# A change to a kernel

A Trainium2 kernel in raw Bass. Each change is traced through the code before it is run; then its result is given, and at the end why.

## The inputs

From the reference program:

~~~python
D_MODEL = 1024
BATCH = 1
SEQ = 256
DEPTH = 2
GRID_W = 64
MEM_LEN = 256
HEAD_DIM = 64
Q_BLOCK = 128
ROPE_THETA = 10000.0
LN_EPS = 1e-5
RMS_EPS = 1e-6
NA_HEADS = 4
NA_ROWS = 8
NA_COLS = 16
GQA_HEADS = 8
GQA_KV_HEADS = 2
GQA_GROUP = GQA_HEADS // GQA_KV_HEADS
MLA_HEADS = 4
MLA_Q_RANK = 256
MLA_KV_RANK = 128
MLA_NOPE = 64
MLA_ROPE = 32
MLA_V = 64
N_BRANCH = 3
A_WIDTH = NA_HEADS * HEAD_DIM
B_WIDTH = GQA_HEADS * HEAD_DIM
C_WIDTH = MLA_HEADS * MLA_V
IN_SPLITS = (A_WIDTH, A_WIDTH, A_WIDTH,
             B_WIDTH, GQA_KV_HEADS * HEAD_DIM, GQA_KV_HEADS * HEAD_DIM,
             MLA_Q_RANK, MLA_KV_RANK, MLA_ROPE,
             N_BRANCH * D_MODEL)
IN_COLS = sum(IN_SPLITS)
MEM_HEADS = 4
MEM_HEAD_DIM = D_MODEL // MEM_HEADS
D_FF = ((8 * D_MODEL // 3 + 127) // 128) * 128
N_EXPERTS = 8
TOP_K = 2
N_DENSE = (DEPTH + 1) // 2
N_MOE = DEPTH // 2
ALPHA = (2 * DEPTH) ** 0.25
BETA = (8 * DEPTH) ** -0.25
ATT_HEADS = D_MODEL // HEAD_DIM
MAX_REACH = 2048
def setup_inputs(seed=0):
    out = dict(first_inputs(seed))
    for name, value in second_inputs(seed + 1).items():
        if name != "x":
            out[name + "_2"] = value
    return out
def setup_inputs(seed=0):
    import zlib
    import numpy as np
    out = dict(_drawn_inputs(seed))
    spreads = {}
    factors = {'na_rpb': 2.83,
     'gqa_q_norm': 8.0,
     'gqa_k_norm': 8.0,
     'mla_q_norm': 4.377,
     'mla_kv_norm': 3.814,
     'ssm_a_re_2': 200.0,
     'ssm_glu_b_2': 8.0,
     'ssm_a_im_2': 30.76,
     'ssm_log_dt_2': 34.648,
     'ssm_b_re_2': 42.792,
     'ssm_b_im_2': 42.856,
     'ssm_c_re_2': 43.44,
     'ssm_c_im_2': 42.568}
    for name, (base, spread) in spreads.items():
        noise = np.random.default_rng([zlib.crc32(name.encode()), seed]).standard_normal(out[name].shape)
        drawn = base * np.exp(spread * noise) if base else spread * noise
        out[name] = jnp.asarray(drawn.astype(out[name].dtype))
    for name, factor in factors.items():
        out[name] = (out[name] * factor).astype(out[name].dtype)
    return out
~~~

## The kernel

This version passes the check below. Parts that the changes do not touch are left out, as marked.

~~~python
import itertools
from contextlib import ExitStack, contextmanager
import numpy as np
import concourse.bass as bass
from concourse import mybir
ALU = mybir.AluOpType
ACT = mybir.ActivationFunctionType
F32 = mybir.dt.float32
U32 = mybir.dt.uint32
AX = mybir.AxisListType
P = 128
T = 256
NT = T // P
D = 1024
KD = D // P
DEPTH = 2
GRID_W = 64
# ... lines 18 to 21 left out
NA_HEADS, NA_COLS = 4, 16
# ... lines 23 to 26 left out
D_FF = ((8 * D // 3 + 127) // 128) * 128
KF = D_FF // P
N_EXPERTS = 8
# ... lines 30 to 33 left out
Z_WIDTHS = [512, 512, 416, 512] + [512] * 6
# ... lines 35 to 43 left out
EVEN_IN, EVEN_OUT = 5120, 1536
# ... lines 45 to 52 left out
SLOT = 4096
NSLOT, ALL_SLOTS = 6, 5
HID_CHUNKS = D_FF // 256
DOWN_GROUPS = [3, 3, 3, 3, 2, 2, 2, 2, 2]
QUAD = 32
N_GROUPS, GROUP, PASSES = 2, 4, 3
LIGHT, FEW = 2 * QUAD, 3 * QUAD
SLOTS, PUT_BLOCKS = 2 * P + 2 * QUAD, 4
PASS_SLOT = (0, 2 * P, P)
PASS_HID = (0, 512, 256)
HID_ROW = 640
# ... lines 64 to 70 stand in the diff
SUM_CHUNKS = (1, 3, 5, 7)
SUM_STEP = 2
UNREAD_CHUNKS = [(0, 9)] + [(1, c) for c in range(2, HID_CHUNKS, 2)]
DOWN_TURNS = (((0, 1, 2),), ((0, 1), (2,)))
C_ID, C_COSB, C_SINB, C_COSC, C_SINC, C_COS2, C_SIN2, C_MASK = 0, 128, 192, 256, 288, 320, 336, 352
C_TIME, C_IOTA8 = 736, 992
# ... lines 77 to 80 left out
def few_slot(first, i):
    return (first + FEW_FIRST + i) % NSLOT
# ... lines 83 to 96 left out
        self.eng, self.sems = eng, sems
# ... lines 98 to 102 left out
    def at(self, name, count):
        return self.sems(name), self.value(name, count)
    def next(self, name, k=1):
        self.seen[name] = self.seen.get(name, 0) + k
        return self.at(name, self.seen[name])
# ... lines 108 to 111 left out
        before = dict(self.seen)
# ... lines 113 to 123 left out
    def __init__(self, name, n, views, filled="banks_filled", uses=0):
        self.name, self.n, self.views, self.filled = name, n, views, filled
        self.next, self.uses = 0, [uses] * n
        self.order = list(range(n))
    def emptied(self, b):
        return f"{self.name}{b}_emptied"
def program(nc, d, out, stop=None):
    ctx = ExitStack()
    with ctx:
        def sb(name, shape, dt=F32):
            return ctx.enter_context(nc.sbuf_tensor(name, shape, dt))
        sem_table = {}
        def sems(name):
# ... lines 137 to 151 stand in the diff
        stats = sb("stats", [P, NT, 2, 6])
        first_columns = sb("first_columns", [P, 2, KD])
# ... lines 154 to 156 left out
        smax = sb("smax", [P, 2, NT])
# ... lines 158 to 164 left out
        gate = sb("gate", [P, NT, N_EXPERTS + 1])
        tmp8 = sb("tmp8", [P, NT, N_EXPERTS])
        chosen = sb("chosen", [P, NT, N_EXPERTS])
        place = sb("place", [P, NT, N_EXPERTS + 1])
        most = sb("most", [P, 1])
        count_key = sb("count_key", [P, N_EXPERTS])
        ranked = sb("ranked", [P, N_EXPERTS])
        order_i = sb("order_i", [P, N_EXPERTS], U32)
        over_second = sb("over_second", [P, NT, N_EXPERTS])
        order_f = sb("order_f", [P, N_EXPERTS])
# ... lines 175 to 182 stand in the diff
        e_min = sb("e_min", [P, 2, 2, NT])
        e_sum = sb("e_sum", [P, 2, 2, NT])
        e_rec = sb("e_rec", [P, 2, 2, NT])
        pool_scale = sb("pool_scale", [P, POOL_W // P])
        headT = att[:, 0:4096]
        yT = att[:, 4096:6144].rearrange("p (k t) -> p k t", t=T)
# ... lines 189 to 230 left out
        few_hid = few_hid_flat.rearrange("p (b n) -> p b n", b=2)
        h_rows = att[:, 0:2048].rearrange("p (t n) -> p t n", t=NT)
        few_T = [[att[:, 2048 + k * SLOTS:2048 + (k + 1) * SLOTS] for k in range(KD)],
# ... lines 234 to 243 left out
        few_silu = head_gain[:, :].rearrange("p (b n) -> p b n", n=256)
# ... lines 245 to 299 left out
        pairs = Banks("pair", 2, pair_mem)
# ... lines 301 to 303 left out
        jobs, tiles_used = {}, [0]
        ended_in = {}
        block = ctx.enter_context(nc.Block())
# ... lines 307 to 312 stand in the diff
            return STAGES.index(stage) < n_stages
        PER_EXPERT = {"all_filled": HID_CHUNKS * 2 + 2, "all_pair0_emptied": 7, "all_pair1_emptied": 6,
                      "all_bank0_emptied": 3, "all_bank1_emptied": 3, "all_bank2_emptied": 3, "all_bank3_emptied": 2,
                      "silu_done": HID_CHUNKS}
        for s in range(ALL_SLOTS):
            PER_EXPERT[f"all{s}_landed"] = 16 * 4
# ... lines 319 to 322 left out
        IN_FEW_STEPS = {"picks_ready": NT * (N_GROUPS - 1), "gated_ready": N_GROUPS - 1, "few_silu_done": N_GROUPS * HID_CHUNKS * PASSES,
                        "last_half_ready": 1, "hidden_turned": N_GROUPS * HID_CHUNKS}
        @block.tensor
        def _(pe):
            L = Line(pe, sems)
# ... lines 328 to 333 stand in the diff
                ins = pe.matmul(o, lhsT, rhs, **flags)
                if slot_owed[0] is not None:
                    ins.then_inc(sems(slot_owed[0]), 1)
                    slot_owed[0] = None
                return ins
# ... lines 339 to 356 left out
            def end_late(ins, name):
                ring, b, _, use = jobs[name]
                filled["banks_filled"] += 1
                jobs[name] = (ring, b, filled["banks_filled"], use)
                end(ins)
            def end(ins, ring=banks):
                ins.then_inc(sems(ring.filled), 1)
            def emptied(name):
                ring, b, _, use = jobs[name]
                return L.at(ring.emptied(b), use)
# ... lines 367 to 390 left out
            def few_fill(loads=1):
                n = few_tiles[0]
                few_tiles[0] += 1
                s = few_slot(tiles_used[0], n)
                few_taken[s] += loads
                pe.wait_ge(*L.at(f"few{s}_landed", 16 * few_taken[s]))
                return s
            def few_pair(shared=False):
                if shared:
                    s = few_fill(2)
                    return [(s, 0), (s, SLOT // 2)]
                return [(few_fill(), 0), (few_fill(), 0)]
# ... lines 403 to 408 left out
            def product(name, lhsT, k_tiles, widths, group):
                tiles = weight_tiles(k_tiles, widths, group)
# ... lines 411 to 429 left out
            def entry(name, tname, src, widths, ready, in_halves=False):
                ahead, tiles, rows = {}, {}, set()
# ... lines 432 to 513 left out
            def heads(name, specs, filler=iter(()), steps=2, before=lambda i: None, behind=lambda i: None):
                n = len(specs)
                for i in range(n + 2):
                    filling[0] = (name, min(i, n - 1))
                    before(i)
                    if i < n:
                        qk, v, width, natural = specs[i]
# ... lines 521 to 537 left out
                    if i >= 2:
                        m = i - 2
                        qk, v, width, natural = specs[m]
# ... lines 541 to 829 left out
            def dense_ffn(name, tname):
                assert tiles_used[0] == first_ffn_tile
                outs, tiles = [], []
# ... lines 833 to 895 left out
            def first_accumulators(name):
                first = begin(pairs, (name, "A"), late=True)
# ... lines 898 to 908 left out
            def seven_rows(name, rows, sums, tokens_of, ready, each_row, last_sum=None):
                early, later = begin(pairs, (name, "A"), late=True), begin(pairs, (name, "B"), late=True)
# ... lines 911 to 1044 left out
            def few_up_pass(g, c, q, o, pair):
                for k in range(KD):
                    if c == 0 and q == 0:
                        pe.wait_ge(*emptied(("few_T", g, k)))
                    for j in range(4):
                        s, at = pair[owner(q, j)]
                        tile = weights[:, s, at + 512 * k:at + 512 * k + 512]
                        out, flow = o[QUAD * j:QUAD * j + QUAD, :], tile
                        if q == 1:
                            out = out[:, 0:256].rearrange("p (a n) -> p a n", a=2)
                            flow = tile.rearrange("p (a h n) -> p a h n", a=2, h=2)[:, :, j // 2, :]
                        ins = mm(out, few_T[g][k][:, quad_columns(q, j)], flow, start=(k == 0), stop=(k == KD - 1))
                        yield k == KD - 1, j, ins
# ... lines 1058 to 1073 left out
            def few_pass(q, steps, pair, name=None):
                (a, _), (b, _) = pair
                for last, j, ins in steps:
                    if last and a != b and (q, j) in ((1, 2), (2, 1)):
                        ins.then_inc(sems(f"few{a}_used"), 1)
                if name:
                    end_late(ins, name)
                if q and name:
# ... lines 1082 to 1095 stand in the diff
                        few_gather(1, c - 1)
                    if q == 1 and (g, c) == (0, PUT_CHUNK):
# ... lines 1098 to 1108 left out
            def few_down(g, passes):
# ... lines 1110 to 1114 left out
                for n, nk in enumerate(few_steps(g, passes)):
                    final = k0 + nk == KF
                    pe.wait_ge(*L.at("hidden_turned", HID_CHUNKS * g + (k0 + nk + 1) // 2))
                    for q in passes:
                        if q != 1:
                            pair = few_pair(shared=nk * D < SLOT)
# ... lines 1121 to 1179 left out
            def moe():
# ... lines 1181 to 1189 left out
                mm(o[:, 0:8], upper, chosen[:, 0, :], start=True, stop=True)
                mm(o[:, 8:16], ones, chosen[:, 0, :], start=True, stop=False)
# ... lines 1192 to 1201 stand in the diff
                after, L.seen = L.seen, seen
                with pe.Else():
                    for s in range(ALL_SLOTS):
                        pe.sem_inc(sems(f"all{s}_used"), 1)
                    for ring, used in zip((pairs, banks), uses):
                        for i in range(ring.n):
                            pe.wait_ge(*L.at(ring.emptied(i), used[i]))
# ... lines 1209 to 1212 left out
                    for s in range(NSLOT):
                        pe.sem_inc(sems(f"few{s}_used"), few_uses(tiles_used[0], s))
# ... lines 1215 to 1218 left out
            def ffn(l):
                if l == 0:
                    dense_ffn(("ffn", 0), ("hT", "ffn", l))
                else:
                    pe.wait_ge(*L.next("router_landed", 16))
                    o = begin(pairs, ("router", l), late=True)
                    for t in range(NT):
# ... lines 1226 to 1228 left out
                        for k in range(KD):
                            if k % 4 == 0:
                                pe.wait_ge(*emptied((("hT", "ffn", l), t, k // 4)))
# ... lines 1232 to 1235 left out
            def even():
# ... lines 1237 to 1387 left out
                tiles = []
# ... lines 1389 to 1408 left out
            def odd():
# ... lines 1410 to 1431 left out
                for c in range(2):
                    both, third = begin(pairs, ("do", c), late=True), begin(banks, ("do", c, "third"), late=True)
                    first, second, last = both[:, 0, :], both[:, 1, :], begin(banks, ("do", c, "last"), late=True)
# ... lines 1435 to 1490 left out
        def consumer(L):
            def filled(name):
                return L.at(jobs[name][0].filled, jobs[name][2])
            def bank(name):
                ring, b, _, _ = jobs[name]
                return ring.views[b], sems(ring.emptied(b))
            def emptied(name):
                ring, b, _, use = jobs[name]
                return L.at(ring.emptied(b), use)
            return filled, bank, emptied
# ... lines 1501 to 1503 left out
        def _(ve):
            L = Line(ve, sems)
            filled, bank, emptied = consumer(L)
            norms = [0]
            def link(ins):
                ins.then_inc(sems("vector_step"), 1)
                ve.wait_ge(*L.next("vector_step"))
# ... lines 1511 to 1532 left out
            def norm_slot():
                s = norms[0] % 2
                norms[0] += 1
                ve.wait_ge(*L.next(f"norm_par{s}_landed", 16))
                return norm_par[:, s, 0, :], norm_par[:, s, 1, :]
# ... lines 1538 to 1559 left out
                      .then_inc(sems("normed"), 1)
                else:
                    ve.scalar_tensor_tensor(h[:, t, :], h[:, t, :], rstd[:, t, 0:1], b, ALU.mult, ALU.add)\
                      .then_inc(sems("normed"), 1)
# ... lines 1564 to 1574 left out
                      .then_inc(sems("normed"), 1)
# ... lines 1576 to 1591 left out
                                        ALU.mult, ALU.mult).then_inc(sems("normed"), 1)
# ... lines 1593 to 1614 left out
            def mixer(l):
# ... lines 1616 to 1826 left out
                rows = hT[:, :, :].rearrange("p (r x) t -> p r x t", x=2)
# ... lines 1828 to 1852 left out
            def cross(l):
                memory = big_flat[:, 0:2048].rearrange("p (t n) -> p t n", t=NT)
                base = (first_ffn_tile + HID_CHUNKS + len(FEW_DOWN) if l else 0) + first_mem_tile
# ... lines 1856 to 1900 left out
                weight_sums(base + 6, xo_sums, 3)
                for m in range(1, MEM_HEADS):
                    store((name, "value", m), m)
# ... lines 1904 to 1909 stand in the diff
                ve.wait_ge(*emptied(("router", 1)))
                for t in range(NT):
                    ins = ve.max(top[:, t, :], logit[:, t, :])
                link(ins)
                for t in range(NT):
                    ins = ve.tensor_scalar(over_second[:, t, :], logit[:, t, :], top[:, t, 1:2], None, ALU.is_ge)
# ... lines 1916 to 1931 left out
                link(ve.memset(gate[:, :, 8:9], 0.0))
                ve.wait_ge(*filled(("counts",)))
                o, free = bank(("counts",))
# ... lines 1935 to 1941 stand in the diff
                ve.wait_ge(*filled(("places",)))
# ... lines 1943 to 1949 stand in the diff
                ranked_columns(place, rank_place)
                ve.wait_ge(*L.next("count_ready"))
# ... lines 1952 to 1969 left out
            def picks(g):
                for t in range(NT):
                    at = rank_place[:, t, :].rearrange("p (x g y) -> p g x y", x=2, g=2)[:, g, :, :]
                    first, third = pick[:, t, 0:2 * P], pick[:, t, 2 * P:SLOTS]
# ... lines 1974 to 1977 left out
                    ve.tensor_tensor(third.rearrange("p (y n) -> p y n", y=2),
                                     bc(const[:, C_TIME + 1 + LIGHT:C_TIME + 1 + FEW], 1, [P, 2, QUAD]),
                                     bc(at[:, 0, :], 2, [P, 2, QUAD]), ALU.is_equal).then_inc(sems("picks_ready"), 1)
                ve.wait_ge(*L.next("picks_ready", NT))
            def gated_picks(g):
                for t in range(NT):
# ... lines 1984 to 1988 left out
                    for copy_of in range(2):
                        own = 2 * P + (P + LIGHT) * copy_of
                        other = 2 * P + LIGHT + LIGHT * copy_of
                        o = gated[g][:, t, own:own + LIGHT].rearrange("p (y n) -> p y n", y=2)
                        ve.memset(gated[g][:, t, other:other + LIGHT], 0.0)
# ... lines 1994 to 2009 stand in the diff
                        ins = ve.transpose(dst, src)
                return ins
            def few_gathered(g, k):
                copy(("few_T", g, k), few_T[g][k], lambda o: o[:, 0:SLOTS])
# ... lines 2014 to 2016 left out
            def few_group(g):
                if g == 0:
                    few_put(0)
                    ve.wait_ge(*emptied(("few_put", 0)))
                    picks(1)
# ... lines 2022 to 2035 stand in the diff
                        if q == 1 and g == 0 and 1 <= c <= KD:
                            few_gathered(1, c - 1)
# ... lines 2038 to 2045 left out
                else:
# ... lines 2047 to 2052 left out
                    ve.tensor_copy(few_y[2][:, 512:D], o[:, 1, :]).then_inc(free, 1)
# ... lines 2054 to 2234 left out
            def rows_added_in_turn(name, par, alpha, halves=False):
                k5, k1 = d_kept
                early, early_free = bank((name, "A"))
# ... lines 2238 to 2268 left out
            def rows_added(name, par, alpha=1.0):
# ... lines 2270 to 2278 left out
                first, second = bank((name, "A"))[0], bank((name, "B"))[0]
# ... lines 2280 to 2306 left out
            def ffn(l):
                if l == 0:
                    ve.wait_ge(*filled((("hT", "ffn", l), 1, 1)))
# ... lines 2310 to 2317 stand in the diff
                            ve.wait_ge(*L.next("norm_par1_landed", 16))
                        pre_row(t, norm_par[:, 1, 0, :])
                    moe(row)
                    row(1)
                    norms[0] += 1
# ... lines 2323 to 2622 left out
        def _(act):
# ... lines 2624 to 2672 left out
            def rows(name, roots=1):
# ... lines 2674 to 2682 left out
            def crossed_chunk(name, c):
# ... lines 2684 to 2687 left out
                def gate(t, ready):
# ... lines 2689 to 2727 left out
            def mixer(l):
# ... lines 2729 to 2747 left out
                def keep(x, label):
                    gate = ("g", l, x)
# ... lines 2750 to 2851 left out
            for l in range(DEPTH):
# ... lines 2853 to 2871 left out
                if on(f"ffn{l}"):
# ... lines 2873 to 2877 left out
                    else:
# ... lines 2879 to 2881 left out
                        largest = act.value_load(most_i[0:1, 0:1], min_val=0, max_val=2 * KEY * T)
                        with act.If(largest > KEY * FEW):
                            with L.loop(N_EXPERTS, PER_EXPERT):
                                ffn_body(("ffn", l))
                        with act.Else():
                            for g in range(N_GROUPS):
                                for c in range(HID_CHUNKS):
# ... lines 2889 to 2896 stand in the diff
                act.wait_ge(*L.next("biases_set"))
                time = const[:, C_TIME:C_TIME + T]
                def turns(b):
# ... lines 2900 to 2904 left out
                    act.activation(S, C, ACT.Identity, bias=bias_values[:, 0:1]).then_inc(sems("turns_ready"), 1)
# ... lines 2906 to 2924 left out
                for t in range(NT):
                    row_root(t)
                    act.wait_ge(*L.at("normed", NT * 6 + 1 + 2 * t))
# ... lines 2928 to 2957 left out
                for f in range(4):
                    ins = act.activation(e_sig[:, f, :], o[:, f // 2, f % 2 * T:(f % 2 + 1) * T], ACT.Sigmoid,
                                         bias=ssm_cols[:, 1, f:f + 1])
# ... lines 2961 to 2984 left out
            if on("odd"):
                def opened(c):
                    g = odd_T[:, 4 * c:4 * c + 4, :]
                    act.activation(g, g, ACT.Silu).then_inc(sems("pool_gates_open"), 1)
                tiles = [("dz", 2), ("dz", 3)] + [("dgT", c) for c in range(4)]
                for i, name in enumerate(tiles):
                    if i:
                        act.wait_ge(*emptied(tiles[i - 1]))
# ... lines 2993 to 2995 left out
                act.wait_ge(*emptied(tiles[-1]))
# ... lines 2997 to 3010 left out
                act.activation(rstd[:, 1, 0:1], rstd[:, 1, 2:3], ACT.Sqrt, scale=1.0 / D, bias=rstd[:, 1, 1:2])\
                   .then_inc(sems("root_ready"), 1)
        @block.gpsimd
# ... lines 3014 to 3026 stand in the diff
                    gp.wait_ge(*L.at("rows_embedded", 1))
                    gp.wait_ge(*L.at("normed", NT * (n - 1) + (n == 8)))
                gp.dma_start(norm_par[:, n % 2, :, :].rearrange("p a n -> p (a n)"),
                             d["norms"][n:n + 1, :].to_broadcast([P, 2 * D])).then_inc(sems(f"norm_par{n % 2}_landed"), 16)
            gp.wait_ge(*L.next("const_landed", 16))
            gp.dma_start(router_w[:, :, :], d["router"].rearrange("p (k n) -> p k n", n=N_EXPERTS))\
              .then_inc(sems("router_landed"), 16)
            gp.dma_start(ssm_par[:, :, :], d["ssm_par"].rearrange("p (c j) -> p c j", c=3))\
              .then_inc(sems("ssm_par_landed"), 16)
            for l in range(DEPTH):
                if on(f"mix{l}"):
                    if l:
                        gp.wait_ge(*L.at("normed", NT * 2))
# ... lines 3040 to 3047 stand in the diff
                        for hh in range(2):
                            gp.dma_start(bias[:, hh, :, :], d["bias"][l, 2 * m + hh].rearrange("p (t k) -> p t k", t=NT))\
                              .then_inc(sems(f"bias{hh}_landed"), 16)
                if on(f"mem{l}"):
# ... lines 3052 to 3068 stand in the diff
                    gp.wait_ge(*L.next("pool_step"))
                def rotate(t):
                    for name in ("eq", "ek"):
                        for c in range(2):
                            gp.wait_ge(*emptied((name, c, t)))
# ... lines 3074 to 3083 left out
                    gp.tensor_tensor(x2, x2, t2, ALU.add).then_inc(sems("e_rotated"), 1)
                    gp.wait_ge(*L.next("e_rotated"))
                for b in range(SSM_TILES // 2):
                    S, C = sinT[:, b % 2, :, :], cosT[:, b % 2, :, :]
                    gp.wait_ge(*L.next("scans_ready"))
                    if b >= 2:
                        gp.wait_ge(*L.next("states_used"))
                    gp.tensor_tensor(ta, C, scanned[:, 1, :, :], ALU.mult)
                    gp.tensor_tensor(tb, S, scanned[:, 0, :, :], ALU.mult).then_inc(sems("pool_step"), 1)
                    gp.wait_ge(*L.next("pool_step"))
                    gp.tensor_tensor(ssm_state[b % 2][:, 1, :, :], ta, tb, ALU.add).then_inc(sems("im_ready"), 1)
                    gp.wait_ge(*L.next("im_ready"))
                    if b in (5, 6):
                        rotate(b - 5)
            if on("odd"):
# ... lines 3099 to 3108 stand in the diff
                i = n[0]
                n[0] += 1
                s = i % NSLOT
                if s in lent:
                    sp.wait_ge(*L.at(f"few{s}_used", lent.pop(s)))
                into(s, i // NSLOT, src, width)
            def load_all(i, src, width):
                s = i % ALL_SLOTS
                sp.wait_ge(*L.at(f"all{s}_used", i // ALL_SLOTS + 1))
                sp.dma_start(weights[:, s, 0:width], src).then_inc(sems(f"all{s}_landed"), 16)
            def into(s, before, src, width):
                if before:
                    sp.wait_ge(*L.at(f"slot{s}_used", before))
                sp.dma_start(weights[:, s, 0:width], src).then_inc(sems(f"slot{s}_landed"), 16)
# ... lines 3123 to 3132 left out
            def few_loads(first):
                taken = [0] * NSLOT
                fill = 0
                for g in range(N_GROUPS):
                    mine = [2 * g, 2 * g + 1, 4 + 2 * g, 5 + 2 * g]
                    parts = [("moe_up", 4096 * c, 4096, pair) for c in range(HID_CHUNKS) for pair in range(2)]
                    for passes in DOWN_TURNS[g]:
                        steps = few_steps(g, passes)
# ... lines 3141 to 3150 stand in the diff
                                if taken[s]:
                                    sp.wait_ge(*L.at(f"few{s}_used", taken[s]))
                                else:
                                    sp.wait_ge(*L.at(f"slot{s}_used", sum(j % NSLOT == s for j in range(first))))
                            sp.dma_start(weights[:, s, into:into + width], src).then_inc(sems(f"few{s}_landed"), 16)
                            if width == SLOT or into:
# ... lines 3157 to 3159 left out
            def token_row(t):
                sp.dma_start(h[:, t, :], d["x"][t * P:(t + 1) * P, :]).then_inc(sems(f"x{t}_landed"), 16)
            half = KD // 2 * Z_WIDTHS[0]
            token_row(0)
            sp.dma_start(const[:, C_ID:C_ID + P], d["const"][:, C_ID:C_ID + P]).then_inc(sems("ident_landed"), 16)
            sp.dma_start(weights[:, 0, 0:half], d["w_in"][0][:, 0:half]).then_inc(sems("half_tile_landed"), 16)
# ... lines 3166 to 3168 left out
            sp.dma_start(weights[:, 0, half:2 * half], d["w_in"][0][:, half:2 * half]).then_inc(sems("slot0_landed"), 16)
            n[0] += 1
            for l in range(DEPTH):
                if on(f"mix{l}"):
                    parts = weight_tiles(KD, Z_WIDTHS, KD)
                    for c, _, nk, w, off in parts[:4]:
                        if (l, c) != (0, 0):
                            load(d["w_in"][l][:, off:off + nk * w], nk * w)
                        if (l, c) == (0, 1):
                            sp.dma_start(const[:, P:C_END], d["const"][:, P:C_END]).then_inc(sems("const_landed"), 16)
# ... lines 3179 to 3192 left out
                if on(f"ffn{l}"):
                    if l == 0:
                        for src, width in expert(d["ffn_up"][0], d["ffn_down"][0], FEW_DOWN):
# ... lines 3196 to 3201 stand in the diff
                        sp.wait_ge(*L.next("count_ready"))
                        largest = sp.value_load(most_i[0:1, 0:1], min_val=0, max_val=2 * KEY * T)
# ... lines 3204 to 3209 stand in the diff
                                for i, (src, width) in enumerate(expert(up, down, DOWN_GROUPS)):
                                    load_all(i, src, width)
                        with sp.Else():
                            for _ in loads:
                                pass
                        lent.update((s, few_uses(first, s)) for s in range(NSLOT))
# ... lines 3216 to 3230 left out
            rows = out.rearrange("a (t p) n -> p (a t) n", p=P)
            parts = ((0, 0, D), (1, 0, D // 2), (1, D // 2, D))
            for t, a, z in parts:
                sp.wait_ge(*L.next("rows_done"))
                sp.dma_start(rows[:, t, a:z], h[:, t, a:z]).then_inc(sems("out_stored"), 16)
            sp.wait_ge(sems("out_stored"), 16 * len(parts))
# ... lines 3237 to 3239 left out
    out, at = np.empty((P, k // P * n), w.dtype), 0
    starts = [sum(widths[:c]) for c in range(len(widths))]
    for c, k0, nk, width, off in weight_tiles(k // P, widths, group):
# ... lines 3243 to 3249 left out
def _window_index():
    rows = T // GRID_W
    r, c = np.arange(T) // GRID_W, np.arange(T) % GRID_W
    first = np.clip(c - NA_COLS // 2, 0, GRID_W - NA_COLS)
# ... lines 3254 to 3269 left out
    for at, rot in ((C_COSB, HD), (C_COSC, ROPE_C)):
# ... lines 3271 to 3296 left out
def _layout(i):
# ... lines 3298 to 3301 left out
    norms = [(a["emb_ln_g"], a["emb_ln_b"])]
# ... lines 3303 to 3369 left out
~~~

## The check

Each version is built for the chip and then run in the instruction-level simulator with its race detector on. The run must end, and the outputs must be finite and agree with the reference within bounds. A version can fail by a data race, a semaphore race, a deadlock, NaN or inf, wrong values, a read of memory that it has not written, or a refusal by the build. The simulator fills memory that was never written with NaN and refuses most reads of bytes that still belong to an earlier tile.

## Change 1, to the kernel above

~~~diff
--- before.py
+++ after.py
@@ -64,7 +64,9 @@
 KEY = 8
 FEW_DOWN = [4, 4, 4, 4, 4, 2]
 LAST_DOWN = [4, 4, 4, 4, 2, 2, 2]
-FEW_FILLS = N_GROUPS * (GROUP * (HID_CHUNKS + len(FEW_DOWN) - 1) + 2)
+EARLY = 2
+EARLY_AT = 2048
+FEW_FILLS = N_GROUPS * (GROUP * (HID_CHUNKS + len(FEW_DOWN) - 1) + 2) - EARLY
 FEW_FIRST = -FEW_FILLS % NSLOT
 FEW_AHEAD = GROUP
 PUT_CHUNK = HID_CHUNKS - 1
@@ -137,15 +139,21 @@
             if name not in sem_table:
                 sem_table[name] = ctx.enter_context(nc.semaphore(name))
             return sem_table[name]
+        tiles_at = -(-nc.sbuf_base // 32) * 32
         weights = sb("weights", [P, NSLOT, SLOT])
-        h = sb("h", [P, NT, D])
+        big_flat = sb("big", [P, NT * EVEN_IN])
         hT = sb("hT", [P, KD, T])
-        big_flat = sb("big", [P, NT * EVEN_IN])
-        att = sb("att", [P, 6144])
         prob = sb("prob", [P, 2, NT, T])
         probT = sb("probT", [P, 2, NT, T])
         bias = sb("bias", [P, 2, NT, T])
+        gate_tokens = sb("gate_tokens", [P, 1024])
         norm_par = sb("norm_par", [P, 2, 2, D])
+        big_at = NSLOT * SLOT
+        bias_at = big_at + NT * EVEN_IN + 2048 + 1024 + 1024
+        tiles = nc.alloc_sbuf_tensor_at("tiles", [P, bias_at + SLOT], F32, offset=tiles_at)
+        early_at = [bias_at, big_at + EARLY_AT]
+        h = sb("h", [P, NT, D])
+        att = sb("att", [P, 6144])
         head_gain = sb("head_gain", [P, 1024])
         const = sb("const", [P, C_END])
         k_rope = sb("k_rope", [P, NT, ROPE_C])
@@ -175,8 +183,9 @@
         rank_place = sb("rank_place", [P, NT, N_EXPERTS])
         rank_gate = sb("rank_gate", [P, NT, N_EXPERTS])
         bias_values = sb("bias_values", [P, 3])
-        gate_tokens = sb("gate_tokens", [P, 1024])
-        most_i = sb("most_i", [P, 1], mybir.dt.int32)
+        moe_i = sb("moe_i", [P, 4], mybir.dt.int32)
+        most_i, where_i, other_i = moe_i[:, 0:1], moe_i[:, 1:3], moe_i[:, 3:4]
+        class_key, first_bonus = gate[:, 0, 0:N_EXPERTS], gate[:, 1, 0:N_EXPERTS]
         ssm_par = sb("ssm_par", [P, 3, SSM_TILES])
         ssm_s = sb("ssm_s", [P, 16, SSM_TILES])
         ssm_cols = sb("ssm_cols", [P, 2, 4])
@@ -307,6 +316,7 @@
         first_mem_tile = len(Z_WIDTHS) + 2 + 3 + 2
         first_ffn_tile = first_mem_tile + 4 + 4
         first_odd_tile = first_ffn_tile + HID_CHUNKS + len(FEW_DOWN) + len(Z_WIDTHS) + 2 + 3 + 2 + 4 + 4 + 8 + 1 + 2 + 2 + 2
+        first_moe_tile = first_ffn_tile + HID_CHUNKS + len(FEW_DOWN) + len(Z_WIDTHS) + 2 + 3 + 2 + 8
         STAGES = ["emb", "mix0", "mem0", "ffn0", "mix1", "mem1", "ffn1", "even", "odd"]
         n_stages = len(STAGES) if stop is None else STAGES.index(stop) + 1
         def on(stage):
@@ -328,6 +338,7 @@
             filled = {"banks_filled": 0, "all_filled": 0}
             few_tiles, few_taken = [0], [0] * NSLOT
             all_tiles = [0]
+            first_at = []
             slot_owed = [None]
             filling = [None]
             def mm(o, lhsT, rhs, **flags):
@@ -1082,14 +1093,41 @@
                     slot_owed[0] = f"few{b}_used"
                 elif q:
                     ins.then_inc(sems(f"few{b}_used"), 1)
+            def first_expert_rows(c, k, where):
+                base = few_slot(tiles_used[0], 3 * c + 1) * SLOT + 512 * k
+                return tiles[:, base:base + early_at[0] - few_slot(tiles_used[0], 1) * SLOT + 512][:, bass.ds(where, 512)]
+            def few_early_pass(c, q, o, s, other):
+                w = QUAD if q == 1 else 2 * QUAD
+                for k in range(KD):
+                    if c == 0 and q == 0:
+                        pe.wait_ge(*emptied(("few_T", 0, k)))
+                    for x in range(2):
+                        tile = weights[:, s, 512 * k:512 * k + 512] if x else first_expert_rows(c, k, first_at[q // 2])
+                        at = PASS_SLOT[q] + w * x
+                        ins = mm(o[w * x:w * x + w, :], few_T[0][k][:, at:at + w], tile, start=(k == 0), stop=(k == KD - 1))
+                        if (q, k, x) == (2, KD - 1, 0):
+                            ins.then_inc(sems(f"few{other}_used"), 1)
+                end_late(ins, ("few_up", 0, c, q))
+                if q:
+                    slot_owed[0] = f"few{s}_used"
             def few_up(g, c):
-                pair = few_pair()
+                early = g == 0 and c < EARLY
+                if early:
+                    pe.wait_ge(*L.at(f"early{c}_landed", 16))
+                    mine, other = few_fill(), few_fill()
+                else:
+                    pair = few_pair()
                 for q in range(PASSES):
-                    if q == 2:
+                    if q == 2 and early:
+                        mine = few_fill()
+                    elif q == 2:
                         pair = few_pair()
                     name = ("few_up", g, c, q)
                     o = begin(banks, name, late=True)
-                    few_pass(q, few_up_pass(g, c, q, o, pair), pair, name)
+                    if early:
+                        few_early_pass(c, q, o, mine, other)
+                    else:
+                        few_pass(q, few_up_pass(g, c, q, o, pair), pair, name)
                     if q == 0 and (g, c) == (0, 0):
                         few_put(0)
                     if q == 1 and g == 0 and 1 <= c <= KD:
@@ -1192,10 +1230,15 @@
                 end(mm(o[:, 8:16], upper, chosen[:, 1, :], start=False, stop=True))
                 unread_products(6)
                 largest = few_gather_all(0)
+                assert early_at[0] - early_at[1] == SLOT * (few_slot(tiles_used[0], 1) - few_slot(tiles_used[0], 4))
                 start = counts()
                 seen, uses = dict(L.seen), [list(ring.uses) for ring in (pairs, banks)]
                 pairs.next = banks.next = 0
                 with pe.If(largest <= KEY * FEW):
+                    pe.wait_ge(*L.next("where_ready"))
+                    for i in range(2):
+                        first_at.append(pe.value_load(where_i[0:1, i:i + 1], min_val=0, max_val=early_at[0]
+                                                      - few_slot(tiles_used[0], 1) * SLOT))
                     few_group(0)
                     few_group(1)
                     few_last_sums_ended()
@@ -1904,6 +1947,9 @@
                 rows_added_in_turn(("xo", l), norm_slot(), ALPHA, True)
             def route():
                 ve.memset(ones, 1.0)
+                link(ve.tensor_scalar(first_bonus, const[:, C_IOTA8:C_IOTA8 + 8], 0.0, 0.5, ALU.is_equal, ALU.mult))
+                ve.scalar_tensor_tensor(first_bonus, const[:, C_IOTA8:C_IOTA8 + 8], -1.0 / 16, first_bonus,
+                                        ALU.mult, ALU.add)
                 ve.wait_ge(*filled(("router", 1)))
                 o, free = bank(("router", 1))
                 ve.tensor_copy(logit[:, :, :], o[:, 0, 0:NT * 8].rearrange("p (t n) -> p t n", t=NT)).then_inc(free, 1)
@@ -1935,7 +1981,12 @@
                 ve.scalar_tensor_tensor(count_key[:, :], o[:, 0:8], float(KEY), iota8, ALU.mult, ALU.subtract).then_inc(free, 1)
                 ve.wait_ge(*emptied(("counts",)))
                 link(ve.max(ranked[:, :], count_key[:, :]))
-                ve.max_index(order_i[:, :], ranked[:, :], count_key[:, :]).then_inc(sems("order_ready"), 1)
+                link(ve.scalar_tensor_tensor(class_key, count_key[:, :], ranked[:, 3:4], first_bonus,
+                                             ALU.is_ge, ALU.add))
+                link(ve.max(order_f[:, :], class_key))
+                ve.max_index(order_i[:, :], order_f[:, :], class_key).then_inc(sems("order_ready"), 1)
+                ve.wait_ge(*L.next("order_ready"))
+                ve.tensor_tensor(other_i[:, :], order_i[:, 0:1], order_i[:, 4:5], ALU.add).then_inc(sems("other_ready"), 1)
                 link(ve.tensor_scalar(most[:, :], ranked[:, 4:5], float(KEY * (FEW - LIGHT)), ranked[:, 0:1], ALU.add, ALU.max))
                 ve.tensor_copy(most_i[:, :], most[:, :]).then_inc(sems("count_ready"), 1)
                 ve.wait_ge(*L.next("chosen_ready"))
@@ -1943,7 +1994,6 @@
                 o, free = bank(("places",))
                 ve.tensor_tensor(place[:, :, 0:8], o[:, 0:16].rearrange("p (t n) -> p t n", t=NT), chosen[:, :, :],
                                  ALU.mult).then_inc(free, 1)
-                ve.wait_ge(*L.next("order_ready"))
                 link(ve.tensor_copy(order_f[:, :], order_i[:, :]))
                 link(ve.tensor_tensor(by_rank[:, :, :], bc(order_f[:, :], 2, [P, 8, 8]), bc(iota8, 1, [P, 8, 8]), ALU.is_equal))
                 ve.wait_ge(*emptied(("places",)))
@@ -1994,16 +2044,17 @@
                         ins = ve.tensor_tensor(o, third, bc(at[:, 0, :], 2, [P, 2, QUAD]), ALU.mult)
                 ins.then_inc(sems("gated_ready"), 1)
                 L.passed("gated_ready")
-            def few_turned(c, q):
-                for j in range(4):
+            def few_turned(c, q, early=False):
+                for j in range(2 if early else 4):
                     rows = slice(QUAD * j, QUAD * j + QUAD)
                     for r in range(4):
-                        if q == 1:
+                        if q == 1 and not early:
                             cols = slice(PASS_HID[q] + QUAD * r, PASS_HID[q] + QUAD * r + QUAD)
                             at = (2 * c + j // 2) * SLOTS + PASS_SLOT[q] + QUAD * (j % 2)
                             src, dst = few_hid[rows, c % 2, cols], few_hidT[QUAD * r:QUAD * r + QUAD, at:at + QUAD]
                         else:
-                            src = few_hid[rows, c % 2, PASS_HID[q]:PASS_HID[q] + 2 * P]\
+                            at = PASS_HID[2 if early else q]
+                            src = few_hid[rows, c % 2, at:at + 2 * P]\
                                 .rearrange("p (a r n) -> p a r n", a=2, r=4)[:, :, r, :]
                             dst = few_hidT[QUAD * r:QUAD * r + QUAD, 2 * c * SLOTS:2 * (c + 1) * SLOTS]\
                                 .rearrange("p (a n) -> p a n", a=2)[:, :, PASS_SLOT[q] + QUAD * j:PASS_SLOT[q] + QUAD * j + QUAD]
@@ -2022,14 +2073,15 @@
                     gated_picks(1)
                 for c in range(HID_CHUNKS):
                     for q in range(PASSES):
-                        w = P if q == 1 else 2 * P
+                        early = q == 1 and g == 0 and c < EARLY
+                        w, rows, at = (2 * P, 2 * QUAD, PASS_HID[2]) if early else (P if q == 1 else 2 * P, P, PASS_HID[q])
                         ve.wait_ge(*L.next("few_silu_done"))
                         ve.wait_ge(*filled(("few_up", g, c, q)))
                         o, free = bank(("few_up", g, c, q))
-                        ve.tensor_tensor(few_hid[:, c % 2, PASS_HID[q]:PASS_HID[q] + w],
-                                         few_silu[:, (PASSES * c + q) % 4, 0:w], o[:, w:2 * w], ALU.mult).then_inc(free, 1)
+                        ve.tensor_tensor(few_hid[0:rows, c % 2, at:at + w], few_silu[0:rows, (PASSES * c + q) % 4, 0:w],
+                                         o[0:rows, w:2 * w], ALU.mult).then_inc(free, 1)
                         ve.wait_ge(*emptied(("few_up", g, c, q)))
-                        ins = few_turned(c, q)
+                        ins = few_turned(c, q, early)
                         if q == PASSES - 1:
                             ins.then_inc(sems("hidden_turned"), 1)
                             L.passed("hidden_turned")
@@ -2310,8 +2362,11 @@
                     link(ve.tensor_scalar(h[:, :, :], h[:, :, :], ALPHA, None, ALU.mult))
                     dense_ffn(("ffn", 0))
                 else:
-                    after = norm_slot()
+                    after = [norm_par[:, norms[0] % 2, i, :] for i in range(2)]
+                    norms[0] += 1
                     def row(t, between=lambda: None):
+                        if t == 0:
+                            ve.wait_ge(*L.next("norm_par0_landed", 16))
                         row_norm(t, *after)
                         between()
                         if t == 0:
@@ -2889,8 +2944,9 @@
                                     for q in range(PASSES):
                                         act.wait_ge(*filled(("few_up", g, c, q)))
                                         o, _ = bank(("few_up", g, c, q))
-                                        w = P if q == 1 else 2 * P
-                                        act.activation(few_silu[:, (PASSES * c + q) % 4, 0:w], o[:, 0:w], ACT.Silu)\
+                                        early = q == 1 and g == 0 and c < EARLY
+                                        w, used = (2 * P, 2 * QUAD) if early else (P if q == 1 else 2 * P, P)
+                                        act.activation(few_silu[0:used, (PASSES * c + q) % 4, 0:w], o[0:used, 0:w], ACT.Silu)\
                                            .then_inc(sems("few_silu_done"), 1)
             if on("even"):
                 tau = ssm_s[:, 4, :]
@@ -3014,13 +3070,20 @@
         def _(gp):
             L = Line(gp, sems)
             filled, bank, emptied = consumer(L)
-            norms = [0]
             gp.memset(bias_values[:, 0:1], ROUND)
             gp.memset(bias_values[:, 2:3], RMS_EPS)
             gp.memset(bias_values[:, 1:2], TURN / 4).then_inc(sems("biases_set"), 1)
-            def norm_params():
-                n = norms[0]
-                norms[0] += 1
+            def first_expert_at():
+                span = float(early_at[0] - few_slot(first_moe_tile, 1) * SLOT)
+                gp.wait_ge(*L.next("order_ready"))
+                gp.tensor_copy(smax[:, 0, 0:1], order_i[:, 0:1]).then_inc(sems("pool_step"), 1)
+                gp.wait_ge(*L.next("pool_step"))
+                gp.tensor_scalar(smax[:, 1, 0:1], smax[:, 0, 0:1], 0.0, span, ALU.is_equal, ALU.mult)
+                gp.tensor_scalar(smax[:, 1, 1:2], smax[:, 0, 0:1], 0.0, span, ALU.is_gt, ALU.mult)\
+                  .then_inc(sems("pool_step"), 1)
+                gp.wait_ge(*L.next("pool_step"))
+                gp.tensor_copy(where_i[:, :], smax[:, 1, :]).then_inc(sems("where_ready"), 1)
+            def norm_params(n):
                 if n >= 10:
                     gp.wait_ge(*L.at("row_summed", NT))
                 elif n >= 2:
@@ -3040,8 +3103,8 @@
                     gp.dma_start(head_gain[:, :], d["head_gain"][l:l + 1, :].to_broadcast([P, 1024]))\
                       .then_inc(sems("head_gain_landed"), 16)
                     if l == 0:
-                        norm_params()
-                        norm_params()
+                        norm_params(0)
+                        norm_params(1)
                     for m in range(PAIRS_A):
                         if m or l:
                             gp.wait_ge(*emptied((("m", l - (m == 0)), "score", (m - 1) % PAIRS_A)))
@@ -3052,17 +3115,22 @@
                     gp.wait_ge(*L.at("merged", 4 * (l + 1)))
                     gp.dma_start(big_flat[:, 0:2048].rearrange("p (t n) -> p t n", t=NT),
                                  d["mem"].rearrange("(t p) n -> p t n", p=P)).then_inc(sems("mem_landed"), 16)
-                    norm_params()
-                    norm_params()
+                    norm_params(5 if l else 2)
+                    if l == 0:
+                        norm_params(3)
                 if on(f"ffn{l}"):
-                    norm_params()
+                    norm_params(7 if l else 4)
+                    if l:
+                        first_expert_at()
+                        gp.wait_ge(*filled(("few_up", 0, 0, PASSES - 1)))
+                        norm_params(6)
             if on("even"):
                 gp.wait_ge(*L.at("normed", NT * 6 + 1))
                 gp.dma_start(att[:, 2048:4096], d["ssm_w"]).then_inc(sems("ssm_w_landed"), 16)
                 gp.dma_start(ssm_cols[:, :, :], d["ssm_vec"].rearrange("p (c k) -> p c k", c=2))\
                   .then_inc(sems("ssm_vec_landed"), 16)
-                norm_params()
-                norm_params()
+                norm_params(8)
+                norm_params(9)
                 ta, tb = pool_tmp
                 def stepped(ins):
                     ins.then_inc(sems("pool_step"), 1)
@@ -3099,10 +3167,11 @@
                 gp.wait_ge(*L.at("row_summed", NT))
                 gp.dma_start(att[:, 4096:6144], d["window"]).then_inc(sems("window_landed"), 16)
                 gp.dma_start(pool_scale[:, :], d["pool_scale"]).then_inc(sems("pool_scale_landed"), 16)
-                norm_params()
+                norm_params(10)
         @block.sync
         def _(sp):
             L = Line(sp, sems)
+            filled, bank, emptied = consumer(L)
             n = [0]
             lent = {}
             def load(src, width):
@@ -3141,10 +3210,14 @@
                         parts += [("moe_down", D * sum(steps[:n]), D * nk, pair) for n, nk in enumerate(steps)
                                   for pair in range(2) if 2 * pair in passes]
                     for name, at, width, pair in parts:
-                        for x in (2 * pair, 2 * pair + 1):
-                            if name == "moe_up" and at == 0:
+                        early = g == 0 and name == "moe_up" and at < EARLY * SLOT
+                        for x in ((1, 0), (3,))[pair] if early else (2 * pair, 2 * pair + 1):
+                            if name == "moe_up" and at == (EARLY * SLOT if g == 0 and x in (0, 2) else 0):
                                 mine[x] = sp.value_load(order_i[0:1, mine[x]:mine[x] + 1], min_val=0, max_val=N_EXPERTS - 1)
-                            src = d[name][bass.ds(mine[x], 1)].rearrange("e p n -> p (e n)")[:, at:at + width]
+                            if early and (at, x) == (0, 0):
+                                sp.wait_ge(*L.next("other_ready"))
+                                other = sp.value_load(other_i[0:1, 0:1], min_val=0, max_val=N_EXPERTS - 1)
+                            src = d[name][bass.ds(other if early and x == 0 else mine[x], 1)].rearrange("e p n -> p (e n)")[:, at:at + width]
                             s = few_slot(first, fill)
                             into = SLOT // 2 if width < SLOT and x % 2 else 0
                             if into == 0:
@@ -3196,6 +3269,13 @@
                             load(src, width)
                     else:
                         first = n[0]
+                        assert first == first_moe_tile
+                        sp.wait_ge(*L.at("normed", NT * 5))
+                        sp.dma_start(tiles[:, early_at[0]:early_at[0] + SLOT], d["moe_up"][0][:, 0:SLOT])\
+                          .then_inc(sems("early0_landed"), 16)
+                        sp.wait_ge(*filled((("xo", l), 5)))
+                        sp.dma_start(tiles[:, early_at[1]:early_at[1] + SLOT], d["moe_up"][0][:, SLOT:2 * SLOT])\
+                          .then_inc(sems("early1_landed"), 16)
                         sp.wait_ge(*L.next("order_ready"))
                         loads = few_loads(first)
                         ahead = [next(loads) for _ in range(FEW_AHEAD)]
@@ -3204,6 +3284,8 @@
                         with sp.If(largest > KEY * FEW):
                             for s in ahead:
                                 sp.wait_ge(*L.at(f"few{s}_landed", 16))
+                            for i in range(EARLY):
+                                sp.wait_ge(*L.at(f"early{i}_landed", 16))
                             with L.loop(N_EXPERTS, PER_EXPERT) as ex:
                                 up = d["moe_up"][bass.ds(ex, 1)].rearrange("e p n -> p (e n)")
                                 down = d["moe_down"][bass.ds(ex, 1)].rearrange("e p n -> p (e n)")
~~~

### Trace

1. Hunks in order.
- Constants: EARLY=2, EARLY_AT=2048, FEW_FILLS less 2.
- SBUF reordered: weights, big, hT, prob, probT, bias, gate_tokens, norm_par, then alias `tiles` over them.
- `moe_i` holds most, where, other. `class_key` and `first_bonus` alias `gate`.
- `first_moe_tile` is new.
- PE: `first_expert_rows`, `few_early_pass`, early branch in `few_up`, `where_ready` wait and two `value_load`s.
- Vector: `route` ordering, `other_ready`, `few_turned`/`few_hid` early shapes, norm wait moved into `row`.
- Act: early Silu shape.
- Pool: `first_expert_at`, norms numbered, order 5, 7, 6.
- SP: early fills, two early DMAs, heavy-branch waits.

2. Alias geometry. big_at = 6·4096 = 24576. bias_at = 24576+10240+2048+1024+1024 = 38912. The tile 38912..43008 covers bias (1024), gate_tokens (1024) and norm_par slot 0 (2048), ending at slot 1. All sizes are multiples of 32 bytes, so the tensors abut. early_at = [38912, 26624]; the second is big[2048:6144]. Growth is 12 bytes, which stays inside the 32-byte step between the starts of tensors, so no space sum is needed.

3. Slots. D_FF = 2816, HID_CHUNKS = 11. FEW_FILLS = 2·(4·16+2)−2 = 130; FEW_FIRST = −130 mod 6 = 2. first_moe_tile = 25+17+17+8 = 67. Fill 0 sits in slot 69%6 = 3, fill 1 in 4, fill 4 in 1. The assert needs 38912−26624 = 12288 = 4096·(4−1): true. The last fill, 129, uses slot 0, and the next plain load (67) uses slot 1. Consistent.

4. Does the dynamic slice stay inside? Span = 38912−16384 = 22528. For c=0, k=7: base 16384+3584, slice length 23040, end 43008, exactly the size of `tiles`. For c=1 the base is slot 1, and 4096+22528 = 26624 = early_at[1]. In bounds.

5. Is the right expert read? `first_bonus` is 0.5 for expert 0 and −i/16 for the rest. The top four get 1 added (at least 0.5625), while the others stay at or below 0.5, so classes remain apart and values are distinct. Expert 0 is order[0] or order[4], and `other_i` = order[0]+order[4] is the remaining one. SP fills x = 1, then 0 (other), then 3. PE takes mine = fill 0, other = fill 1, and at q=2 mine = fill 2. If order[0]==0, where = (span, 0): q 0 and 1 read early, q 2 reads slot 4. Otherwise where = (0, span): the reverse. For c=1, fills 3, 4, 5 match `3 * c + 1` = 4. At c=2, `mine[0]` and `mine[2]` are loaded before first use (at == 8192). Correct.

6. Semaphores of fills. few{other}_used increments on the q=2, k=7, x=0 matmul, the last possible read of that slot. few{s}_used after q=1 rides on the next matmul, and after q=2 likewise. One increment per fill, as `taken` expects. The first four fills go to slots 3, 4, 5, 0, each waiting for its last plain tile; the heavy branch waits 16 on four distinct slots. It closes.

7. PSUM at q=1 early. x=0 writes partitions 0:32, x=1 writes 32:64, each 512 columns. The Trainium skill's PSUM page says `first_mm` clears the bank only on the quadrants written, so the interleaved starts do not clear each other. q=0 and q=2 use rows 0:64 and 64:128. Act writes 64 rows by 256, Vector reads o[0:64, 256:512], and both use rows that were written.

8. Transposes. Early q=1 stores hidden at columns 256:512 and turns them to (2c+a)·320+256+32j. The old form used (2c + j//2)·320+256+32·(j%2): same destination. q=2 of the same chunk then rewrites columns 256:512. Can that write overtake the transposes' reads? Both are Vector instructions; the VectorE page states the next op does not start until the pipeline empties, and the queue is strict FIFO. The warned hazard is a read after write, and that one is covered by the wait on `emptied(("few_up", g, c, q))`. Closed as write after read.

9. Early0 writer. It waits `normed` ≥ 10, norms 0..4 done. Norm 4, in slot 0, is consumed, and layer 1's mixer, which reads bias, is behind it. Norm 5 uses slot 1. Norm 6 (slot 0) is now loaded after `filled(("few_up", 0, 0, PASSES - 1))`, so all c=0 reads of early0 are done, and PE itself waited `early0_landed`. Norm 7 waits 12, the end of norm 5. Vector takes `after` from slot 6%2 = 0 and waits `norm_par0_landed` at row 0, which resembles the slot 1 wait. No cycle: the few-pass needs neither norm 6 nor norm 7.

10. Early1 writer. It waits for product (("xo",1),5). memory holds big[0:2048], below the target. Other uses of big[2048:6144] in cross attention and in the MoE scratch are in left-out lines, as is the job's creation. Nothing printed conflicts.

11. Pool chain. order_ready → copy → pool_step → two compares → pool_step → copy to where_i → where_ready. Each core reads only its own partitions, and steps are waited. where_i has two written columns. PE waits `where_ready` before loading. most_i, other_i and where_i are disjoint words.

12. Alias on `gate`. `first_bonus` is written at the start of `route` and `class_key` after counts; printed lines between touch only gate[:, :, 8:9]. Columns 0:8 survive only if the real gates are computed after `order_ready`; those lines are left out. Removing Vector's later order_ready wait is balanced by the earlier one, before `order_f` is overwritten.

13. Heavy branch. Gp's norm 6 wait relies on PE's compensation in left-out lines; SP waits for both early tiles.

14. Forecast. No printed line gives a failure. The riskiest access is norm 6's DMA over early0, closed by the few_up(0,0,2) wait. The residual risk is the `gate` alias and big[2048:6144]. A pass is expected.

Verdict before the run: it passes the check (chance of passing: 66 in 100).

### Result

The version read memory that it had not written, or went out of bounds.

~~~text
RuntimeError: Attempt to read data for sbuf tensor tiles_49 (id: 14) accessed memory that's potentially conflicting with
  - weights (line 136, 
~~~

## Trying a fix

The message refuses a read through `tiles` because memory it touches may belong to `weights`; line 136 goes with `weights`, and the rest is cut. The change allocates `tiles` over separately allocated tensors. `first_expert_rows` always reads through `tiles`, but slots 4 and 1, filled by fills 1 and 4, are written through `weights[:, s, ...]`; only the tiles at 38912 and 26624 are written through `tiles`. The addresses agree, the tensor names do not. Even a read of an early tile lies in a 23040-column slice across `weights` and other tensors. The repair must give writes and reads one tensor. Sending only fills 1 and 4 through `tiles` would leave overlapping allocations, so `weights`, `big_flat`, `hT`, `prob`, `probT`, `bias`, `gate_tokens` and `norm_par` become views of one allocation.

~~~diff
--- before.py
+++ after.py
@@ -140,16 +140,15 @@
                 sem_table[name] = ctx.enter_context(nc.semaphore(name))
             return sem_table[name]
-        tiles_at = -(-nc.sbuf_base // 32) * 32
-        weights = sb("weights", [P, NSLOT, SLOT])
-        big_flat = sb("big", [P, NT * EVEN_IN])
-        hT = sb("hT", [P, KD, T])
-        prob = sb("prob", [P, 2, NT, T])
-        probT = sb("probT", [P, 2, NT, T])
-        bias = sb("bias", [P, 2, NT, T])
-        gate_tokens = sb("gate_tokens", [P, 1024])
-        norm_par = sb("norm_par", [P, 2, 2, D])
         big_at = NSLOT * SLOT
-        bias_at = big_at + NT * EVEN_IN + 2048 + 1024 + 1024
-        tiles = nc.alloc_sbuf_tensor_at("tiles", [P, bias_at + SLOT], F32, offset=tiles_at)
+        hT_at = big_at + NT * EVEN_IN
+        bias_at = hT_at + 2048 + 1024 + 1024
+        tiles = sb("tiles", [P, bias_at + 2048 + 4 * D])
+        weights = tiles[:, 0:big_at].rearrange("p (s n) -> p s n", n=SLOT)
+        big_flat = tiles[:, big_at:hT_at]
+        hT = tiles[:, hT_at:hT_at + 2048].rearrange("p (k t) -> p k t", t=T)
+        prob, probT, bias = [tiles[:, at:at + 1024].rearrange("p (b t n) -> p b t n", b=2, t=NT)
+                             for at in (bias_at - 2048, bias_at - 1024, bias_at)]
+        gate_tokens = tiles[:, bias_at + 1024:bias_at + 2048]
+        norm_par = tiles[:, bias_at + 2048:bias_at + 2048 + 4 * D].rearrange("p (b a n) -> p b a n", b=2, a=2)
         early_at = [bias_at, big_at + EARLY_AT]
         h = sb("h", [P, NT, D])
~~~

Every printed access keeps its byte address, while all parts of the region now belong to one tensor, so no name can conflict with `tiles`. The allocation ends at 45056 columns, the end of `norm_par`, and the space total stays the same. The new risk is a left-out line that needs a tensor handle where a view now stands. A race over `big[2048:6144]` or the `gate` alias, hidden by the first fault, weighs as much. Chance of passing: 70 in 100.

The patched version failed with a data race.

~~~text
RaceCondition: Single-core race (core 0)
WRITE(tiles) without proper synchronization with prior op READ(tiles) which is DVE instruction #985, but this WRITE is only synchronized with DVE instructions through #984.
Prior Instruction I-10925 : DVE StreamTranspose wait:S[bank1_emptied]>=43 out=[dt.float32@tiles_set+24832:[[45056, 32], [320, 2], [1, 32]]] in=[dt.float32@tiles_set+31872:[[45056, 32], [128, 2], [1, 32]]] 
Current Instruction I-10935 : DVE TensorTensor wait:S[banks_filled]>=397 out=[dt.float32@tiles_set+31872:[[45056, 128], [1, 256]]] in=[dt.float32@head_gain_set+512:[[1024, 128], [1, 256]], dt.float32@bank2_set+256:[[512, 128], [1, 256]]] op=AluOpType.mult  update:S[bank2_emptied]++1
~~~

### A second try, on top of the first

The refused alias read is gone; the run shows a second fault that it hid. The prior read at 31872 is a transpose into 24832, which is 24576 + 256, so chunk 0's early pass 1; the current write at 31872 is pass 2's `few_hid` product. The early pass stores and turns at `PASS_HID[2]`, pass 2's columns. Its wait on `emptied` covers only its product, #984; transpose #985 follows, and pass 2 writes unordered. Step 8 closed this wrongly on queue order. The store needs columns with a waited product between read and overwrite. The other half of `few_hid` gives this: halves 1, 0, 0, 1 for passes 1 and 2 of chunks 0 and 1. A `link` would add `vector_step` counts inside a branch whose balancing is left out.

~~~diff
--- before.py
+++ after.py
@@ -2054,5 +2054,5 @@
                         else:
                             at = PASS_HID[2 if early else q]
-                            src = few_hid[rows, c % 2, at:at + 2 * P]\
+                            src = few_hid[rows, (c + early) % 2, at:at + 2 * P]\
                                 .rearrange("p (a r n) -> p a r n", a=2, r=4)[:, :, r, :]
                             dst = few_hidT[QUAD * r:QUAD * r + QUAD, 2 * c * SLOTS:2 * (c + 1) * SLOTS]\
@@ -2078,5 +2078,5 @@
                         ve.wait_ge(*filled(("few_up", g, c, q)))
                         o, free = bank(("few_up", g, c, q))
-                        ve.tensor_tensor(few_hid[0:rows, c % 2, at:at + w], few_silu[0:rows, (PASSES * c + q) % 4, 0:w],
+                        ve.tensor_tensor(few_hid[0:rows, (c + early) % 2, at:at + w], few_silu[0:rows, (PASSES * c + q) % 4, 0:w],
                                          o[0:rows, w:2 * w], ALU.mult).then_inc(free, 1)
                         ve.wait_ge(*emptied(("few_up", g, c, q)))
~~~

Half 0 is read by chunk 0's pass 2 and rewritten by chunk 1's early pass only after chunk 1's pass 0 product was waited for. Half 1 has more products between. Destinations of the transposes and all counts stay the same. Half 1 is now first written in chunk 0, so an older reader of those bytes in a left-out line could race; a further hidden fault over `gate` or `big` remains possible. Chance of passing: 77 in 100.

The patched version passed the check.

The passing run confirms that one allocation and the other half of `few_hid` together clear both refusals; the second patch cures the ordering fault with no added wait. Neither edit of the second patch was run without the other, and the version was not run on a chip. It gives up no early tile. Half 1 is now first written in chunk 0. That `link` could unbalance `vector_step` was a guess at left-out lines.

## Why change 1 failed

The rule for the first fault comes from the stated check and its message: most reads are refused where the bytes still belong to another tensor, under whose name they were written. Before the change `weights` and the others had disjoint allocations, each accessed under its own name. The alias broke that.

The second rule is the race detector's: between two Vector instructions like these, an overwrite needs a wait or an explicit drain that covers the earlier read, and an order within the Vector queue is not counted. Before the change pass 1 stored in columns 512:640 and pass 2 in 256:512. The same columns of one half came back two chunks later, with waited products between. The early store took pass 2's columns with only its own product waited for.

On a chip an operand is a start address and steps, so by the code this aliasing alone would harm nothing: checker only.

The trace in hindsight. Step 2 has its numbers right but stopped short. It noted that the tensors abut and that `tiles` lies over them, then treated address arithmetic as enough. It never asked under which tensor name slot bytes are written and read. Step 14 then said that no printed line gives a failure, which is false, and named norm 6's DMA as riskiest instead of this read. Step 4 checked only bounds, and its numbers are right.

Step 8 asked the right question about `few_hid` and answered it from queue order and the pipeline flush, where the check asks for a wait. The waits before the q = 2 `tensor_tensor` are on `few_silu_done` and `filled`, neither on the transposes. The VectorE page also lets an op that is not held start earlier, so the flush was no general proof. By its hold model this product would be held, since its output starts in quadrant 0 and the last transpose's in quadrant 3. Harm on a chip is therefore not shown.

To carry over. When a change lays a new tensor over existing allocations, check each read for the tensor name under which its bytes were written, as well as the addresses. Views cut from one allocation avoid this refusal. When a store moves to columns that another pass uses, find the wait or explicit drain that covers the last read of them, even on the same engine.
